# A change to a kernel

A Trainium2 kernel in Tile for eight cores. Each change is traced through the code before it is run; then its result is given, and at the end why.

## The inputs

From the reference program:

~~~python
D_MODEL = 1024
BATCH = 1
SEQ = 1024
DEPTH = 2
GRID_W = 64
CTX_LEN = 256
N_MIXERS = 3
N_HEADS = 16
N_KV_HEADS = 4
HEAD_DIM = D_MODEL // N_HEADS
Q_PER_KV = N_HEADS // N_KV_HEADS
QKV_DIM = (N_HEADS + 2 * N_KV_HEADS) * HEAD_DIM
ATTN_SCALE = HEAD_DIM ** -0.5
ROPE_THETA = 10000.0
BLOCK_Q = 128
WINDOW = 128
NA_WIN_H = 8
NA_WIN_W = 16
N_GROUPS = 4
EXPERTS_PER_GROUP = 8
N_EXPERTS = N_GROUPS * EXPERTS_PER_GROUP
TOP_K_IN_GROUP = 2
EXPERT_HIDDEN = D_MODEL // 2
MOE_BLOCK = 128
NORM_EPS = 1e-6
NEG_INF = -1e30
N_A_LAYERS = (DEPTH + N_MIXERS - 1) // N_MIXERS
N_B_LAYERS = (DEPTH + N_MIXERS - 2) // N_MIXERS
N_C_LAYERS = DEPTH // N_MIXERS
kernel_name = 'hybrid_dit_window_dense_natten_hmoe'
_drawn_inputs = setup_float32
def setup_float32(seed: int = 0) -> dict:
    key = jax.random.key(0)
    ks = jax.random.split(key, 24)
    def nrm(k, shape, s):
        return jax.random.normal(k, shape, jnp.float32) * s
    d, f, hd = D_MODEL, EXPERT_HIDDEN, N_HEADS * HEAD_DIM
    return {
        'x': nrm(ks[0], (BATCH, SEQ, d), 1.0),
        'c': nrm(ks[1], (BATCH, d), 1.0),
        'ctx': nrm(ks[2], (BATCH, CTX_LEN, d), 1.0),
        'c_ctx': nrm(ks[3], (d,), 1.0),
        'w_ada': nrm(ks[4], (DEPTH, d, 6 * d), 0.5 * d ** -0.5),
        'b_ada': nrm(ks[5], (DEPTH, 6 * d), 0.02),
        'g_attn': 1.0 + nrm(ks[6], (DEPTH, d), 0.05),
        'w_qkv': nrm(ks[7], (DEPTH, d, QKV_DIM), d ** -0.5),
        'w_o': nrm(ks[8], (DEPTH, hd, d), hd ** -0.5),
        'sink_a': nrm(ks[9], (N_A_LAYERS, N_HEADS), 1.0),
        'gq_b': 1.0 + nrm(ks[10], (N_B_LAYERS, HEAD_DIM), 0.05),
        'gk_b': 1.0 + nrm(ks[11], (N_B_LAYERS, HEAD_DIM), 0.05),
        'rpb_c': nrm(ks[12], (N_C_LAYERS, N_HEADS, 2 * NA_WIN_H - 1, 2 * NA_WIN_W - 1), 0.5),
        'g_ffn': 1.0 + nrm(ks[13], (DEPTH, d), 0.05),
        'w_group': nrm(ks[14], (DEPTH, d, N_GROUPS), d ** -0.5),
        'b_group': nrm(ks[15], (DEPTH, N_GROUPS), 0.01),
        'w_router': nrm(ks[16], (DEPTH, d, N_EXPERTS), d ** -0.5),
        'b_router': nrm(ks[17], (DEPTH, N_EXPERTS), 0.01),
        'w_gate': nrm(ks[18], (DEPTH, N_EXPERTS, d, f), d ** -0.5),
        'w_up': nrm(ks[19], (DEPTH, N_EXPERTS, d, f), d ** -0.5),
        'w_down': nrm(ks[20], (DEPTH, N_EXPERTS, f, d), f ** -0.5),
        'g_final': 1.0 + nrm(ks[21], (d,), 0.05),
    }
def setup_float32(seed=0):
    import zlib
    import numpy as np
    out = dict(_drawn_inputs(seed))
    spreads = {}
    factors = {'g_attn': 6.578,
     'sink_a': 8.0,
     'gq_b': 8.0,
     'gk_b': 8.0,
     'b_group': 8.0,
     'b_router': 6.091}
    for name, (base, spread) in spreads.items():
        noise = np.random.default_rng([zlib.crc32(name.encode()), seed]).standard_normal(out[name].shape)
        drawn = base * np.exp(spread * noise) if base else spread * noise
        out[name] = __import__('jax').numpy.asarray(drawn.astype(out[name].dtype))
    for name, factor in factors.items():
        out[name] = (out[name] * factor).astype(out[name].dtype)
    return out
def setup_inputs():
    return {k: jnp.asarray(v).astype(jnp.bfloat16) for k, v in setup_float32(0).items()}
~~~

## The kernel

This version passes the check below. Parts that the changes do not touch are left out, as marked.

~~~python
import numpy as np
import concourse.bass as bass
import concourse.tile as tile
from concourse.replica_groups import get_cc_xor_peer_info
from concourse import mybir
from concourse.mybir import ActivationFunctionType as AF, AluOpType as ALU, AxisListType as AX
dt = mybir.dt
BF, F16, F32, I32, U32 = dt.bfloat16, dt.float16, dt.float32, dt.int32, dt.uint32
RG = [list(range(8))]
CORES = ("core_a", "core_b", "hbm")
EPS = 1e-6
def input_shard_spec():
    return {
        "x": (None, CORES, None),
        "ctx": (None, CORES, None),
        "w_ada": (None, None, CORES),
        "b_ada": (None, CORES),
        "w_gate": (None, CORES, None, None),
        "w_up": (None, CORES, None, None),
        "w_down": (None, CORES, None, None),
    }
def _tables():
# ... lines 23 to 38 left out
    NEG = np.float32(-1e30)
# ... lines 40 to 53 left out
def kernel(tc, ins, outs):
# ... lines 55 to 61 left out
    V, S, G, T = nc.vector, nc.scalar, nc.gpsimd, nc.tensor
    def bc(ap, n):
        return ap.unsqueeze(len(ap.shape)).broadcast_to([*ap.shape, n])
    def bcm(ap, n):
        return ap.unsqueeze(1).broadcast_to([ap.shape[0], n, *ap.shape[1:]])
    def rowb(ap, n):
        return ap.broadcast_to([n, *ap.shape[1:]])
    from contextlib import ExitStack
    es = ExitStack()
    P = es.enter_context(tc.sbuf_pool(name="P", bufs=1))
    PS = es.enter_context(tc.psum_pool(name="PS", bufs=1))
    DR = es.enter_context(tc.tile_pool(name="DR", bufs=1, space=bass.MemoryType.DRAM))
    def psA(name="psA", dtype=F32):
        return PS.tile([128, 512 if dtype == F32 else 1024], dtype, name=name, tag="A", bufs=4)
    def psB(name="psB", dtype=F32):
        return PS.tile([128, 512 if dtype == F32 else 1024], dtype, name=name, tag="B", bufs=2)
    def psC(name="psC", dtype=F32):
        return PS.tile([128, 512 if dtype == F32 else 1024], dtype, name=name, tag="C", bufs=2)
    identf = P.tile([128, 128], F32, name="identf")
    G.memset(identf[:], 1.0)
    G.affine_select(identf[:], identf[:], pattern=[[-1, 128]], compare_op=ALU.is_equal, fill=0.0, base=0, channel_multiplier=1)
    ident16 = P.tile([128, 128], F16, name="ident16")
    V.tensor_copy(ident16[:], identf[:])
    identb = P.tile([128, 128], BF, name="identb")
    V.tensor_copy(identb[:], identf[:])
    onesb = P.tile([128, 128], BF, name="onesb")
    V.memset(onesb[:], 1.0)
    ones16 = P.tile([128, 128], F16, name="ones16")
    V.memset(ones16[:], 1.0)
    blk = P.tile([128, 128], BF, name="blk")
# ... lines 92 to 94 left out
    upper = P.tile([128, 128], F16, name="upper")
    G.memset(upper[:], 1.0)
    G.affine_select(upper[:], upper[:], pattern=[[1, 128]], compare_op=ALU.is_gt, fill=0.0, base=0, channel_multiplier=-1)
    epsc = P.tile([128, 1], F32, name="epsc")
    V.memset(epsc[:], EPS)
    iota_f = P.tile([128, 128], F32, name="iota_f")
    G.iota(iota_f[:], pattern=[[1, 128]], base=0, channel_multiplier=0, allow_small_or_imprecise_dtypes=True)
    iota16 = P.tile([128, 128], F16, name="iota16")
    V.tensor_copy(iota16[:], iota_f[:])
    pcol = P.tile([128, 1], F32, name="pcol")
    G.iota(pcol[:], pattern=[[0, 1]], base=0, channel_multiplier=1, allow_small_or_imprecise_dtypes=True)
    zt = P.tile([128, 1024], BF, name="zt")
    V.memset(zt[:], 0.0)
    zt16 = zt
    def warm(n):
        if n:
            wp = psC("warm")
            for _ in range(n):
                T.matmul(wp[:], onesb[:], zt[:, 0:512], start=True, stop=True)
    es.enter_context(tc.manual_schedule(engines={mybir.EngineType.SP}))
    rowsA = P.tile([44, 128], BF, name="rowsA")
    rowsB = P.tile([26, 128], BF, name="rowsB")
    dma = nc.sync.dma_start
    WE = P.tile([128, 5, 12288], BF, name="WE")
# ... lines 119 to 121 left out
    e64 = P.tile([128, 1], F16, name="e64")
    V.tensor_copy(e64[64:128], identf[64:128, 64:65])
    xT = P.tile([128, 8, 160], F32, name="xT")
    modT = P.tile([128, 2, 48, 2], F32, name="modT")
    vecs = P.tile([128, 72], F32, name="vecs")
    GA = P.tile([128, 2, 2, 8, 2], F32, name="GA")
    gfin = vecs[:, 60:68]
    cosin = P.tile([128, 2, 128], F32, name="cosin")
    masks = P.tile([128, 5, 128], BF, name="masks")
    sinkb = P.tile([128, 16], BF, name="sinkb")
    sinkc = P.tile([128, 4], BF, name="sinkc")
    rbias = P.tile([128, 2, 36], BF, name="rbias")
    wr = P.tile([128, 2, 8, 36], BF, name="wr")
    kdl = DR.tile([10, 128, 512], F16, name="kdl")
    kdc = DR.tile([8, 128, 128], F16, name="kdc")
    vdl = DR.tile([10, 128, 256], F16, name="vdl")
    vdc = [DR.tile([256, 256], F16, name=f"vdc{l}") for l in range(2)]
    NTs = [1280, 1024]
    hfds = [DR.tile([NTs[l] + 128, 1024], BF, name=f"hfd{l}") for l in range(2)]
    d2s = [DR.tile([NTs[l] + 128, 1024], BF, name=f"d2_{l}") for l in range(2)]
    def load_wqkv(l, part, gated=None):
        w = ins["w_qkv"][l].rearrange("(k p) f -> p k f", p=128)
        if part == 0:
            dma(out=wq[l][:, :, 1024:1536], in_=w[:, :, 1024:1536])
        else:
            for a in (0, 512):
                i = dma(out=wq[l][:, :, a:a + 512], in_=w[:, :, a:a + 512])
                if gated is not None and a == 0:
                    gate(i, gated)
    def load_wo(l, gated=None):
        w = ins["w_o"][l].rearrange("(k p) f -> p k f", p=128)
        for a in (0, 4):
            i = dma(out=wo_v[:, a:a + 4], in_=w[:, a:a + 4])
            if gated is not None and a == 0:
                gate(i, gated)
    def load_expert(l, e, gated=None, parts=(0, 1, 2)):
        for i in parts:
            k = 4 if i == 2 else 8
            d = dma(out=WE[:, e, 4096 * i:4096 * i + 4096].rearrange("p (k f) -> p k f", k=k), in_=ins[("w_gate", "w_up", "w_down")[i]][l, e].rearrange("(k p) f -> p k f", p=128))
            if gated is not None:
                gate(d, gated)
                gated = None
    def zero_fill(l):
        return dma(out=d2s[l][:].rearrange("(a p) f -> p a f", p=128), in_=bcm(zt[:], (NTs[l] + 128) // 128))
    def gate(inst, after):
        tc.add_manual_dep(inst.ins, after.ins.name, mybir.DependencyInfo(mybir.DependencyClass.Sync, mybir.DependencyReason.DATA), reason="gate")
    def lnexp_after(inst):
        with tc.issue_after(inst.ins):
            return S.preload_act_table_set("natural_log_exp_and_others")
    silh = P.tile([128, 8, 4], F16, name="silh")
    def mod_part(l):
# ... lines 173 to 177 left out
        msum = P.tile([128, 6, 4], F32, name=f"msum{l}")
        V.tensor_copy(msum[:], mp4)
        msend = P.tile([128, 6, 2], F32, name=f"msend{l}")
        V.tensor_tensor(msend[:], msum[:, :, 0:2], msum[:, :, 2:4], op=ALU.add)
        V.tensor_tensor(msend[:], msend[:], bc(vecs[:, 16 + 6 * l:22 + 6 * l], 2), op=ALU.add)
        with tc.collective(replica_groups=RG, shared_outs=[modT[:, l]], sems=1) as cc:
            (r,) = cc.sems
            inc = cc.remote_dma_broadcast_einops(modT[:, l].rearrange("p (r m) t -> p r (m t)", r=8), msend[:].rearrange("p a b -> p (a b)"), remote_sem=r, repeat="R p f -> S p R f")
            cc.wait_inc(r, inc, acquire=[modT[:, l]])
    def mod_ga(l):
        return V.scalar_tensor_tensor(GA[:, l, 0], modT[:, l, 8:16, :], 1.0, bc(vecs[:, 28 + 8 * l:36 + 8 * l], 2), op0=ALU.add, op1=ALU.mult)
    def mod_rest():
        mod_part(1)
        load_wo(0)
        pt = psC("pt_rowsB", BF)
        T.transpose(pt[:, 0:26], rowsB[:], identb[0:26, 0:26])
        V.tensor_copy(vecs[:, 44:70], pt[:, 0:26])
    with tc.sbuf_pool(name="ADA", bufs=1) as pa:
        S.preload_act_table_set("silu_and_others")
        xtok = pa.tile([128, 1024], BF, name="xtok")
        ctok = pa.tile([32, 1024], BF, name="ctok")
# ... lines 199 to 215 left out
        sil = pa.tile([128, 16], F32, name="sil")
# ... lines 217 to 228 left out
        rs0 = P.tile([128, 160], F32, name="rs0")
        st0 = pa.tile([128, 2, 2], F32, name="st0")
        sqt = pa.tile([128, 1024], BF, name="sqt")
        rp0 = psC("rp0")
        for t, (tok, n) in enumerate(((xtok, 128), (ctok, 32))):
            S.activation(sqt[0:n, :], tok[:], AF.Square, accum_out=st0[0:n, t, 0:1])
            with tc.issue_after(pre.ins):
                S.activation(st0[0:n, t, 1:2], st0[0:n, t, 0:1], AF.Ln, bias=epsc[0:n, 0:1], scale=1.0 / 1024)
                S.activation(st0[0:n, t, 0:1], st0[0:n, t, 1:2], AF.Exp, scale=-0.5)
            T.matmul(rp0[:, t * 128:t * 128 + n], st0[0:n, t, 0:1].broadcast_to([n, 128]), identf[0:n, 0:n], start=True, stop=True)
        V.tensor_copy(rs0[:], rp0[:, 0:160])
        mod_part(0)
# ... lines 241 to 252 left out
    def rstd_of(W, n, col=None):
        sq = W.tile([128, 8, 160], BF, name="sq", tag="sq")
# ... lines 255 to 270 left out
        ms = W.tile([128, 160], F32, name="ms", tag="ms")
        S.activation(ms[:, 0:n], ss[:, 0:n], AF.Ln, bias=epsc[:, 0:1], scale=1.0 / 1024)
        rs = W.tile([128, 160], F32, name="rs", tag="rs")
# ... lines 274 to 276 left out
    def norm_mod(W, l, j, n, out32, out16, rs=None):
        if rs is None:
            rs = rstd_of(W, n)
        xn = W.tile([128, 8, 160], F32, name="xn", tag="xn")
# ... lines 281 to 291 left out
                        last[eng] = (V if eng == "V" else G).tensor_scalar(dst[:, k, a:b], xn[:, k, a:b], GA[:, l, j, k, w:w + 1], modT[:, l, 24 * j + k, w:w + 1], op0=ALU.mult, op1=ALU.add)
            if out32 is not None:
                V.tensor_copy(out16[:, ks, 0:n], out32[:, ks, 0:n])
    dg = P.tile([128, 2, 8, 128], F16, name="dg")
    SHb = P.tile([128, 2, 1024], F16, name="SHb")
    wg = P.tile([128, 8, 2, 36], F32, name="wg")
    rconst = P.tile([128, 2, 36], F32, name="rconst")
    def router_prep(l):
        TT = 2 - l
        g0 = None
        wrf = P.tile([128, 8, 36], F16, name=f"wrf{l}", tag="wrf")
        G.tensor_copy(wrf[:], wr[:, l])
        shh = P.tile([128, 8, 2, 2], F16, name=f"shh{l}", tag="shh")
        V.tensor_copy(shh[:, :, :, 0], modT[:, l, 24:32, :])
        V.tensor_tensor(shh[:, :, :, 1], modT[:, l, 24:32, :], shh[:, :, :, 0], op=ALU.subtract)
        rc_ = psC("rconst")
        V.scalar_tensor_tensor(GA[:, l, 1], modT[:, l, 32:40, :], 1.0, bc(vecs[:, 44 + 8 * l:52 + 8 * l], 2), op0=ALU.add, op1=ALU.mult)
        for t in range(TT):
            for k in range(8):
                gi = G.tensor_scalar(dg[:, t, k, :], identf[:], GA[:, l, 1, k, t:t + 1], None, op0=ALU.mult)
                g0 = g0 or gi
            for half in range(2):
                sp = psA("shb")
                for k in range(4):
                    T.matmul(sp[:, k * 128:k * 128 + 128], shh[:, 4 * half + k, t, 0:1].broadcast_to([128, 128]), ident16[:], start=True, stop=True)
                S.activation(SHb[:, t, half * 512:half * 512 + 512], sp[:], AF.Copy)
            V.tensor_tensor(wg[:, :, t, :], wr[:, l], bc(GA[:, l, 1, :, t], 36), op=ALU.mult)
            for i in range(16):
                T.matmul(rc_[:, t * 36:t * 36 + 36], shh[:, i // 2, t, i % 2:i % 2 + 1].broadcast_to([128, 128]), wrf[:, i // 2, :], start=i == 0, stop=i == 15)
        V.tensor_tensor(rconst[:, 0:TT, :], rc_[:, 0:36 * TT].rearrange("p (t f) -> p t f", f=36), bcm(rbias[:, l, :], TT), op=ALU.add)
        return g0
    SHUF = [(i + 16) % 32 for i in range(32)]
    def slot3(off, shape, dtype=F16):
        n = int(np.prod(shape))
        v = WE[:, 3, off:off + n]
        v = v if dtype == BF else v.bitcast(dtype)
        return v if len(shape) == 1 else v.rearrange("p (a b) -> p a b", b=shape[1])
    def attention(l, after_kv, mid_att):
        W = es2.enter_context(tc.sbuf_pool(name=f"AT{l}", bufs=1, reuse_waits="tile"))
# ... lines 331 to 334 left out
        hh16 = W1.tile([128, 8, 160], F16, name="hh16")
        if l == 0:
            h = W1.tile([128, 8, 160], F32, name="h32", tag="h32")
            norm_mod(W1, l, 0, nT, h, hh16, rs0)
            hl16 = W1.tile([128, 8, 160], F16, name="hl16")
# ... lines 340 to 346 left out
        def proj_v(between=None):
            vl = (psA if l == 0 else psB)("vl")
            vc = (psA if l == 0 else psB)("vc")
            for k in range(8):
                if k == 3 and between is not None:
                    between()
                T.matmul(vl[:, 0:256], hh16[:, k, 0:128], wqkv[:, k, 1280:1536], start=k == 0, stop=k == 7)
            for k in range(8):
                T.matmul(vc[0:32, 0:256], hh16[:, k, 128:160], wqkv[:, k, 1280:1536], start=k == 0, stop=k == 7)
            V.tensor_copy(vsend[:, 0, :], vl[:, 0:256])
            S.activation(vsend[0:32, 1, :], vc[0:32, 0:256], AF.Copy)
        vsend = W.tile([128, 2, 256], F16, name="vsend")
        qs = W1.tile([128, 10, 160], F32, name="qs")
        groups = [(8, 9), (0, 1), (2, 3), (4, 5), (6, 7)]
        def proj(grp, only=None):
            nt = 160
            if not only:
                pend_proj[grp[0]] = psA("qk")[:, 0:480].rearrange("p (c t) -> p c t", t=160)
            p3 = pend_proj[grp[0]]
            for ci, c in enumerate(grp):
                if only is not None and ci != only:
                    continue
                for pi, pp in enumerate(parts):
                    for k in range(8):
                        T.matmul(p3[:, ci, 0:nt], wqkv[:, k, c * 128:(c + 1) * 128], pp[:, k, 0:nt],
                                 start=(k == 0 and pi == 0), stop=(k == 7 and pi == len(parts) - 1))
        pend_proj = {}
        def post(grp):
# ... lines 375 to 379 left out
            else:
                sq = W1.tile([128, 3, 160], BF, name="sqq", tag="sqq", bufs=2)
                S.activation(sq[:, 0:n, :], p3[:, 0:n, :], AF.Square)
                sp = psC("sp")
                T.matmul(sp[:, 0:n * 160], blk[:], sq[:, 0:n, :].rearrange("p c t -> p (c t)"), start=True, stop=True)
                ms = W1.tile([128, 480], F32, name="msq", tag="msq", bufs=2)
                S.activation(ms[:, 0:n * 160], sp[:, 0:n * 160], AF.Ln, bias=epsc[:, 0:1], scale=1.0 / 64)
                rq = W1.tile([128, 480], F32, name="rq", tag="rq", bufs=2)
                S.activation(rq[:, 0:n * 160], ms[:, 0:n * 160], AF.Exp, scale=-0.5)
                V.scalar_tensor_tensor(qs[:, c0:c0 + n, :].rearrange("p c t -> p (c t)"), p3[:, 0:n, :].rearrange("p c t -> p (c t)"), gqk[:, 0:1] if isq else gqk[:, 1:2], rq[:, 0:n * 160], op0=ALU.mult, op1=ALU.mult)
        qr = W1.tile([128, 10, 128], F32, name="qr", tag="h32")
        qt = W1.tile([128, 10, 128], F32, name="qt", tag="xn")
        def rope(c0, n, late=False):
            E = G if late else V
            a = qs[:, c0:c0 + n, 0:128]
            V.stream_shuffle(qt[:, c0:c0 + n, :], a, SHUF)
            (V if c0 == 8 else G).tensor_tensor(qr[:, c0:c0 + n, :], a, bcm(cosin[:, 0, :], n), op=ALU.mult)
            E.tensor_tensor(qt[:, c0:c0 + n, :], qt[:, c0:c0 + n, :], bcm(cosin[:, 1, :], n), op=ALU.mult)
            E.tensor_tensor(qr[:, c0:c0 + n, :], qr[:, c0:c0 + n, :], qt[:, c0:c0 + n, :], op=ALU.add)
# ... lines 399 to 408 left out
        vt = W.tile([128, nkb, 4, 65], F16, name="vt")
        G.memset(vt[:, :, :, 64:65], 1.0)
        if l == 0:
            K1 = W.tile([128, 3, 4, 128], F16, name="K1")
            K2 = W.tile([128, 3, 4, 128], F16, name="K2")
            kcr = W.tile([128, 8, 4, 32], F16, name="kcr")
            K1c = W.tile([128, 4, 256], F16, name="K1c")
            K2c = W.tile([128, 4, 256], F16, name="K2c")
            G.tensor_copy(K2[64:128].rearrange("p a g t -> p (a g t)"), e64[64:128].broadcast_to([64, 1536]))
            G.tensor_copy(K2c[64:128].rearrange("p g t -> p (g t)"), e64[64:128].broadcast_to([64, 1024]))
            Q1 = W.tile([128, 16, 128], F16, name="Q1")
            QP1 = W.tile([128, 16, 128], F16, name="QP1")
            QC1 = W.tile([128, 16, 32], F16, name="QC1")
            QC2 = W.tile([128, 16, 32], F16, name="QC2")
            Q2 = W.tile([128, 16, 128], F16, name="Q2")
            QP2 = W.tile([128, 16, 128], F16, name="QP2")
            for q2 in (Q2, QP2, QC2):
                G.memset(q2[64:128], 0.0)
            kls = W.tile([128, 4, 128], F16, name="kls")
            kcs = W.tile([128, 4, 32], F16, name="kcs")
            kl = kls[:].rearrange("p (c h) t -> p c h t", h=2)
            kc = kcs[:].rearrange("p (c h) t -> p c h t", h=2)
            ktmp = W1.tile([128, 2, 160], F16, name="ktmp")
            V.tensor_copy(ktmp[:, :, 0:128], qr[:, 8:10, :])
            S.activation(ktmp[:, :, 128:160], qs[:, 8:10, 128:160], AF.Copy)
            for half in range(2):
                sl = slice(half * 64, half * 64 + 64)
                S.activation(kc[0:64, :, half], ktmp[sl, :, 128:160], AF.Copy)
                S.activation(kl[0:64, :, half], ktmp[sl, :, 0:128], AF.Copy)
                V.tensor_tensor(kc[64:128, :, half], qs[sl, 8:10, 128:160], ktmp[sl, :, 128:160], op=ALU.subtract)
                V.tensor_tensor(kl[64:128, :, half], qr[sl, 8:10, :], ktmp[sl, :, 0:128], op=ALU.subtract)
            with tc.collective(replica_groups=RG, shared_outs=[kdl[1:9], kcr[:], vdl[1:9], vdc[0][:]], sems=2) as cc:
                r, r2 = cc.sems
                inc = cc.remote_dma_broadcast_einops(kdl[1:9], kls[:].rearrange("p g t -> p (g t)"), remote_sem=r, repeat="R p f -> S R p f")
                inc += cc.remote_dma_broadcast_einops(kcr[:].rearrange("p r g t -> p r (g t)"), kcs[:].rearrange("p g t -> p (g t)"), remote_sem=r, repeat="R p f -> S p R f")
                inc2 = cc.remote_dma_broadcast_einops(vdl[1:9], vsend[:, 0, :], remote_sem=r2, repeat="R p f -> S R p f")
                inc2 += cc.remote_dma_broadcast_einops(vdc[0][:].rearrange("(r p) f -> r p f", p=32), vsend[0:32, 1, :], remote_sem=r2, repeat="R p f -> S R p f")
                cc.wait_inc(r, inc, acquire=[kdl[1:9], kcr[:]])
                cc.wait_inc(r2, inc2, acquire=[vdl[1:9], vdc[0][:]])
            dma(out=K1[:].rearrange("p a g t -> p a (g t)"), in_=kdl[bass.ds(pid, 3)].rearrange("a p f -> p a f"))
            dma(out=K2[0:64].rearrange("p a g t -> p a (g t)"), in_=kdl[bass.ds(pid, 3), 0:64].rearrange("a p f -> p a f"))
            for j in range(3):
                dma(out=vt[:, j, :, 0:64], in_=vdl[bass.ds(pid + j, 1)].rearrange("a p (g d) -> (a p) g d", d=64))
        else:
            Q1 = W.tile([128, 16, 128], F16, name="Q1_1")
            QP1 = W.tile([128, 16, 128], F16, name="QP1_1")
            kall = W.tile([128, 8, 4, 160], F16, name="kall1")
            with tc.issue_after(last["G"].ins):
                G.tensor_copy(kall[64:128].rearrange("p r g t -> p (r g t)"), e64[64:128].broadcast_to([64, 5120]))
            with tc.issue_after(last["V"].ins):
                for q1 in (Q1, QP1):
                    V.memset(q1[64:128].rearrange("p h t -> p (h t)").bitcast(U32), 0)
            ksend = W.tile([64, 4, 160], F16, name="ksend1")
            kv = ksend[:].rearrange("p (c h) t -> p c h t", h=2)
            kdst = kall[0:64]
            with tc.manual_schedule(engines={mybir.EngineType.PE}), tc.collective(replica_groups=RG, shared_outs=[kdst, vt[:, 0:8, :, 0:64], vdc[1][:]], sems=2) as cc:
                r, r2 = cc.sems
                proj(groups[0])
                proj(groups[1], 0)
                post(groups[0])
                a = qs[:, 8:10, 0:128]
                V.stream_shuffle(qt[:, 8:10, :], a, SHUF)
                V.tensor_tensor(qr[:, 8:10, :], a, bcm(cosin[:, 0, :], 2), op=ALU.mult)
                V.tensor_tensor(qt[:, 8:10, :], qt[:, 8:10, :], bcm(cosin[:, 1, :], 2), op=ALU.mult)
                for half in range(2):
                    sl = slice(half * 64, half * 64 + 64)
                    S.activation(kv[:, :, half, 128:160], qs[sl, 8:10, 128:160], AF.Copy)
                    V.tensor_tensor(kv[:, :, half, 0:128], qr[sl, 8:10, :], qt[sl, 8:10, :], op=ALU.add)
                inc = cc.remote_dma_broadcast_einops(kdst.rearrange("p r g t -> p r (g t)"), ksend[:].rearrange("p g t -> p (g t)"), remote_sem=r, repeat="R p f -> S p R f")
                proj(groups[1], 1)
                proj(groups[2])
                post(groups[1])
                proj(groups[3])
                post(groups[2])
                proj(groups[4])
                post(groups[3])
                proj_v()
                inc2 = cc.remote_dma_broadcast_einops(vdc[1][:].rearrange("(r p) f -> r p f", p=32), vsend[0:32, 1, :], remote_sem=r2, repeat="R p f -> S R p f")
                inc2 += cc.remote_dma_broadcast_einops(vt[:, 0:8, :, 0:64], vsend[:, 0, :].rearrange("p (g d) -> p g d", d=64), remote_sem=r2, repeat="R p g d -> S p R g d")
                cc.wait_inc(r, inc, acquire=[kdst])
                cc.wait_inc(r2, inc2, acquire=[vt[:, 0:8, :, 0:64], vdc[1][:]])
            kc1 = W.tile([128, 4, 256], F16, name="kc1")
            kv_in.append(G.tensor_copy(kc1[:].rearrange("p g (r t) -> p g r t", t=32), kall[:, :, :, 128:160].rearrange("p r g t -> p g r t")))
        for j in range(2):
            dma(out=vt[:, nkb - 2 + j, :, 0:64], in_=vdc[l][j * 128:(j + 1) * 128, :].rearrange("p (g d) -> p g d", d=64))
        def prep(c0, late=False, steps=(0, 1)):
            cs = slice(c0, c0 + 2)
            if 0 in steps:
                rope(c0, 2, late)
            for half in range(2):
                sl = slice(half * 64, half * 64 + 64)
                if l == 0:
                    for src, q1, q2, a, n, eng in ((qr, Q1, Q2, 0, 128, G), (qs, QP1, QP2, 0, 128, G if late else V), (qs, QC1, QC2, 128, 160, G)):
                        if (q1 is Q1) not in steps:
                            continue
                        v1 = q1[:].rearrange("p (c h) t -> p c h t", h=2)
                        v2 = q2[:].rearrange("p (c h) t -> p c h t", h=2)
                        S.activation(v1[0:64, cs, half, :], src[sl, cs, a:n], AF.Copy)
                        if q1 is QP1:
                            S.activation(v1[64:128, cs, half, :], src[sl, cs, a:n], AF.Copy)
                        else:
                            V.tensor_copy(v1[64:128, cs, half, :], src[sl, cs, a:n])
                        eng.tensor_tensor(v2[0:64, cs, half, :], src[sl, cs, a:n], v1[sl, cs, half, :], op=ALU.subtract)
                else:
                    if 1 in steps:
                        S.activation(Q1[:].rearrange("p (c h) t -> p c h t", h=2)[0:64, cs, half, :], qr[sl, cs, 0:128], AF.Copy)
                    if 0 in steps:
                        G.tensor_copy(QP1[:].rearrange("p (c h) t -> p c h t", h=2)[0:64, cs, half, :], qs[sl, cs, 0:128])
        deferred = []
        pe_q = ExitStack()
        pe_q.enter_context(tc.manual_schedule(engines={mybir.EngineType.PE}))
        for gi, grp in enumerate(groups[1:]):
            c0 = grp[0]
            if l == 0:
                if gi + 3 < len(groups):
                    proj(groups[gi + 3])
                post(grp)
            if gi < 2:
                prep(c0)
            else:
                deferred.append(c0)
            if l == 0 and gi == 1:
                V.tensor_copy(K1c[:].rearrange("p g (r t) -> p g r t", t=32), kcr[:].rearrange("p r g t -> p g r t"))
                V.tensor_copy(K2c[0:64].rearrange("p g (r t) -> p g r t", t=32), kcr[0:64].rearrange("p r g t -> p g r t"))
        pe_q.close()
        after_kv()
        osb = slot3(0, (16, 64))
        oT = slot3(1024, (8, 160))
        nm_all = W.tile([128, 16], F16, name="nm_all")
        mxs = W.tile([128, 16, 3], F32, name="mxs")
        if l == 0:
            esk = W.tile([128, 16], F32, name="esk")
            V.tensor_copy(mxs[:, :, 2], sinkb[:])
        kc_ = K1c if l == 0 else kc1
        def push_rows(cols, dsts):
            n = 128 * len(cols)
            rp = psA("rp")
            for i, c in enumerate(cols):
                T.matmul(rp[:, i * 128:(i + 1) * 128], c.broadcast_to([128, 128]), ident16[:], start=True, stop=True)
            for dst in dsts:
                S.activation(dst, rp[64:65, 0:n].rearrange("p (a b) -> p a b", b=dst.shape[2]), AF.Copy)
        maxed, reduced = {}, []
        def s_steps(u):
            steps = []
            for hd in (2 * u, 2 * u + 1):
                for b in range(1 if l == 0 else 2):
                    def lat(hd=hd, b=b):
                        sp = psA("sp")
                        if l == 0:
                            T.matmul(sp[:, 0:384], Q1[:, hd, :], K1[:, :, u // 2, :], start=True, stop=True)
                            sm = slot3(2304 + 384 * (hd % 2), (384,), BF)
                            V.tensor_tensor_reduce(sm, sp[:, 0:384], masks[:, 0:3, :].rearrange("p a t -> p (a t)"), 1.0, -3e38, ALU.add, ALU.max, mxs[:, hd, 0:1])
                        else:
                            T.matmul(sp[:], Q1[:, hd, :], kall[:, 4 * b:4 * b + 4, u // 2, 0:128], start=True, stop=True)
                            reduced.append(V.tensor_reduce(mxs[:, hd, b:b + 1], sp[:], AX.X, ALU.max))
                    steps.append(lat)
            def ctxs():
                sp = psA("sp_ctx")
                for j in range(2):
                    T.matmul(sp[:, j * 256:j * 256 + 256], QP1[:, 2 * u + j, 0:128], kc_[:, u // 2, :], start=True, stop=True)
                V.tensor_reduce(mxs[:, 2 * u:2 * u + 2, 1 + l], sp[:].rearrange("p (h k) -> p h k", k=256), AX.X, ALU.max)
                us = slice(2 * u, 2 * u + 2)
                nm = nm_all[:, us]
                V.tensor_reduce(nm, mxs[:, us, :], AX.X, ALU.max)
                maxed[u] = V.tensor_scalar(nm, nm, -1.0, None, op0=ALU.mult)
            steps.append(ctxs)
            return steps
        def push(u):
            us = slice(2 * u, 2 * u + 2)
            cols = [nm_all[:, 2 * u + i:2 * u + i + 1] for i in range(2)]
            if l == 0:
                push_rows(cols, [Q2[64:65, us, :], QP2[64:65, us, :]])
                V.tensor_tensor(esk[:, us], sinkb[:, us], nm_all[:, us], op=ALU.add)
                S.activation(esk[:, us], esk[:, us], AF.Exp)
            else:
                push_rows(cols, [Q1[64:65, us, :], QP1[64:65, us, :]])
        banks = ((1, 3), (4, 0), (2,)) if l == 0 else tuple((2 * i, 2 * i + 1) for i in range(5))
        korder = [kb for bk in banks for kb in bk]
        pts = {}
        def t_steps(u):
            us = slice(2 * u, 2 * u + 2)
            g = u // 2
            pT = slot3((4352 if l == 0 else 2304) + u % 3 * nkb * 256, (nkb, 256))
            pts[u] = pT
            steps = []
            for bk in banks:
                def bank(bk=bk):
                    st = psB("st")
                    for j, kb in enumerate(bk):
                        o = st[:, j * 256:j * 256 + 256]
                        if l == 0:
                            lat = kb < 3
                            ks = slice((kb - 3) * 128, (kb - 2) * 128)
                            T.matmul(o, K1[:, kb, g, :] if lat else K1c[:, g, ks], (Q1 if lat else QP1)[:, us, :], start=True, stop=False)
                            T.matmul(o, K2[:, kb, g, :] if lat else K2c[:, g, ks], (Q2 if lat else QP2)[:, us, :], start=False, stop=kb not in (0, 2))
                            if kb in (0, 2):
                                T.matmul(o, identb[:], bcm(masks[:, 3 + kb // 2, :], 2), start=False, stop=True)
                        elif kb < 8:
                            T.matmul(o, kall[:, kb, g, 0:128], Q1[:, us, :], start=True, stop=True)
                        else:
                            T.matmul(o, kc1[:, g, (kb - 8) * 128:(kb - 7) * 128], QP1[:, us, :], start=True, stop=True)
                    i0 = korder.index(bk[0])
                    S.activation(pT[:, i0:i0 + len(bk), :].rearrange("p k t -> p (k t)"), st[:, 0:256 * len(bk)], AF.Exp)
                steps.append(bank)
            return steps
        def av(u):
            us = slice(2 * u, 2 * u + 2)
            pT = pts.pop(u)
            op = psC("op")
            o3 = op[:, 0:130].rearrange("p (h d) -> p h d", d=65)
            for hh in range(2):
                for i, kb in enumerate(korder):
                    T.matmul(o3[:, hh, :], pT[:, i, hh * 128:hh * 128 + 128], vt[:, kb, u // 2, :], start=i == 0, stop=i == nkb - 1)
            den = W.tile([128, 2], F32, name="den", tag="den", bufs=2)
            if l == 0:
                V.tensor_tensor(den[:], o3[:, :, 64], esk[:, us], op=ALU.add)
                V.reciprocal(den[:], den[:])
            else:
                V.reciprocal(den[:], o3[:, :, 64])
            V.tensor_tensor(osb[:, us, :], o3[:, :, 0:64], bc(den[:], 64), op=ALU.mult)
        def out_T(c):
            tp = psC("tp_o", F16)
            T.transpose(tp[:, 0:128], osb[:, 2 * c:2 * c + 2, :].rearrange("p h d -> p (h d)"), ident16[:])
            S.activation(oT[:, c, 0:128], tp[:, 0:128], AF.Copy)
        if l == 0:
            mc = W.tile([128, 4], F32, name="mc")
            nmc = W.tile([128, 4], F16, name="nmc")
            ec = W.tile([128, 4], F32, name="ec")
            pc = slot3(3072, (2, 512))
        def c_scores(gp):
            sp = psA("sp_cc")
            for j in range(2):
                g = 2 * gp + j
                T.matmul(sp[:, j * 256:j * 256 + 256], QC1[:, 4 * g:4 * g + 4, :], K1c[:, g, :], start=True, stop=True)
            V.tensor_reduce(mc[:, 2 * gp:2 * gp + 2], sp[:].rearrange("p (h k) -> p h k", k=256), AX.X, ALU.max)
            if gp == 1:
                V.tensor_tensor(mc[:], mc[:], sinkc[:], op=ALU.max)
                V.tensor_scalar(nmc[:], mc[:], -1.0, None, op0=ALU.mult)
        def c_push():
            push_rows([nmc[:, g:g + 1] for g in range(4)], [QC2[64:65, :, :]])
            V.tensor_tensor(ec[:], sinkc[:], nmc[:], op=ALU.add)
            S.activation(ec[:], ec[:], AF.Exp)
        def c_probs(gp):
            st = psB("st_c")
            for j2 in range(2):
                g = 2 * gp + j2
                for j in range(2):
                    ks = slice(j * 128, 128 + j * 128)
                    o = st[:, (2 * j2 + j) * 128:(2 * j2 + j) * 128 + 128]
                    T.matmul(o, K1c[:, g, ks], QC1[:, 4 * g:4 * g + 4, :], start=True, stop=False)
                    T.matmul(o, K2c[:, g, ks], QC2[:, 4 * g:4 * g + 4, :], start=False, stop=True)
            S.activation(pc[:, gp, :], st[:], AF.Exp)
        def c_av():
            op = psC("op_c")
            o3 = op[:, 0:260].rearrange("p (h d) -> p h d", d=65)
            for g in range(4):
                for j in range(2):
                    a = (2 * (g % 2) + j) * 128
                    T.matmul(o3[:, g, :], pc[:, g // 2, a:a + 128], vt[:, 3 + j, g, :], start=j == 0, stop=j == 1)
            dc = W.tile([128, 4], F32, name="dc")
            V.tensor_tensor(dc[:], o3[:, :, 64], ec[:], op=ALU.add)
            V.reciprocal(dc[:], dc[:])
            oc = slot3(4096, (4, 64))
            V.tensor_tensor(oc, o3[:, :, 0:64], bc(dc[:], 64), op=ALU.mult)
            return oc
        def c_out(oc):
            tp = psC("tp_c", F16)
            for g in range(4):
                T.transpose(tp[0:64, g * 128:(g + 1) * 128], oc[:, g, :], ident16[:])
            t4 = tp[0:64, 0:512].rearrange("p (c h t) -> p c h t", h=2, t=32)
            for half in range(2):
                V.tensor_copy(oT[half * 64:half * 64 + 64, :, 128:160], t4[:, :, half, :])
        ypb = []
        def yap(m):
            n = 3 if l == 0 else 4
            return ypb[m // n][:, (m % n) * nq:(m % n + 1) * nq]
        def wo_mm(c):
            if not ypb:
                ypb.extend(psA("yp") for _ in range(3 if l == 0 else 2))
            nb = 3 if l == 0 else 4
            for m in range(8):
                T.matmul(yap(m), wo_v[:, c, m * 128:(m + 1) * 128], oT[:, c, 0:nq], start=c == 0 and m % nb == 0, stop=c == 7 and (m % nb == nb - 1 or m == 7))
        with tc.manual_schedule(engines={mybir.EngineType.PE}):
            zero = s_steps(0)
            for s in zero[:2]:
                s()
            if l == 1:
                with tc.issue_after(reduced[-1].ins):
                    post(groups[4])
            for s in zero[2:]:
                s()
            first = s_steps(1)
            with tc.issue_after(maxed[0].ins) if l == 1 else ExitStack():
                for s in first[:3 + l]:
                    s()
                push(0)
                for s in first[3 + l:]:
                    s()
            extra = {}
            if l == 0:
                extra = {2: [lambda: c_scores(0), lambda: c_scores(1)], 3: [c_push], 4: [lambda: c_probs(0), lambda: c_probs(1)]}
            for u in range(8):
                if u < 2:
                    with tc.issue_after(maxed[u + 1].ins):
                        prep(deferred[u], True, (0,))
                if u in (1, 2):
                    with tc.issue_after(maxed[u + 1].ins):
                        prep(deferred[u - 1], True, (1,))
                a = t_steps(u)
                if l == 0 and u == 6:
                    c_out(oc)
                b = (s_steps(u + 2) if u + 2 < 8 else []) + extra.get(u, [])
                for i in range(max(len(a), len(b))):
                    if i < len(a):
                        a[i]()
                    if i < len(b):
                        b[i]()
                    if i == (1 if l == 0 else 3):
                        if u + 1 < 8:
                            push(u + 1)
                    if i == 1 and u > 1:
                        out_T(u - 2)
                    if u >= 6 and i < (2 if l == 0 and u == 6 else 3):
                        c = i + (0 if u == 6 else 2 if l == 0 else 3)
                        if c < 6 and not (u == 7 and c == 5):
                            wo_mm(c)
                    if i == 2:
                        if u > 0:
                            av(u - 1)
                        if l == 0 and u == 5:
                            oc = c_av()
                        if u in (2, 3):
                            mid_att(u)
            out_T(6)
            wo_mm(5)
            av(7)
            wo_mm(6)
            out_T(7)
            wo_mm(7)
        e1.close()
        for m in range(8):
            for a, b, w in [(0, 128, 0)] + ([(128, 160, 1)] if l == 0 else []):
                V.scalar_tensor_tensor(xT[:, m, a:b], yap(m)[:, a:b], modT[:, l, 16 + m, w:w + 1], xT[:, m, a:b], op0=ALU.mult, op1=ALU.add)
    def moe(l):
        NFL, FS = 2, 128
        NU = 10
        NB = 48
        W = es2.enter_context(tc.sbuf_pool(name=f"MO{l}", bufs=1, reuse_waits="tile"))
        TT = 2 if l == 0 else 1
        nT = 160 if l == 0 else 128
        NT = 8 * nT
        C = 10 if l == 0 else 8
        segs = [(0, 128), (128, 160)][:TT]
        hfd, d2 = hfds[l], d2s[l]
        L = W.tile([128, TT, 36], F32, name="L")
        V.memset(L[:], 0.0)
        lp = psC("lp")
        l3 = lp[:, 0:72].rearrange("p (t f) -> p t f", f=36)
        rsc = W.tile([128, TT, 2], F32, name="rsc")
        sq = W.tile([128, 8, 160], BF, name="sqm")
        xh = W.tile([128, 8, 160], F16, name="xh")
        ss = psC("ssm")
        htok = W.tile([128, TT, 1024], BF, name="htok")
        hps = [(t, half, b - a, (psA if t == 0 else psB)("hp")) for t, (a, b) in enumerate(segs) for half in range(2)]
        def logits(t, ks):
            a, b = segs[t]
            for k in ks:
                T.matmul(l3[0:b - a, t, :], xT[:, k, a:b], wg[:, k, t, :], start=k == 0, stop=k == 7)
        def squares(t):
            a, b = segs[t]
            for k in range(8):
                T.matmul(ss[0:b - a, t:t + 1], sq[:, k, a:b], onesb[:, 0:1], start=k == 0, stop=k == 7)
            S.activation(rsc[0:b - a, t, 1:2], ss[0:b - a, t:t + 1], AF.Ln, bias=epsc[0:b - a, 0:1], scale=1.0 / 1024)
            S.activation(rsc[0:b - a, t, 0:1], rsc[0:b - a, t, 1:2], AF.Exp, scale=-0.5)
        def turn(t, ks):
            a, b = segs[t]
            for k in ks:
                T.matmul(hps[2 * t + k // 4][3][0:b - a, k % 4 * 128:k % 4 * 128 + 128], xh[:, k, a:b], dg[:, t, k, :], start=True, stop=True)
        with tc.manual_schedule(engines={mybir.EngineType.PE}):
            parts = ((0, 3), (3, 6), (6, 8))
# ... lines 789 to 804 left out
        def write_htok(ts):
            for t, half, n, hp in hps:
                if t == ts:
                    cs = slice(half * 512, half * 512 + 512)
                    V.scalar_tensor_tensor(htok[0:n, t, cs], hp[0:n, :], rsc[0:n, t, 0:1], SHb[0:n, t, cs], op0=ALU.mult, op1=ALU.add)
        def finish_logits():
            for t, (a, b) in enumerate(segs):
                V.scalar_tensor_tensor(L[0:b - a, t, :], l3[0:b - a, t, :], rsc[0:b - a, t, 0:1], rconst[0:b - a, t, :], op0=ALU.mult, op1=ALU.add)
        finish_logits()
        TP = 128
        def wt(shape, name, dtype=F32):
            return W.tile(shape, dtype, name=name)
        m4 = wt([128, TT], "m4")
        V.tensor_reduce(m4[:], L[:, :, 0:4], AX.X, ALU.max)
        d4 = wt([128, TT, 4], "d4")
        V.tensor_tensor(d4[:], L[:, :, 0:4], bc(m4[:], 4), op=ALU.subtract)
        e4 = wt([128, TT, 4], "e4")
        S.activation(e4[:], d4[:], AF.Exp)
        pen = wt([128, TT, 4], "pen")
        V.tensor_scalar(pen[:], d4[:], 0.0, -1e30, op0=ALU.is_lt, op1=ALU.mult)
        lg = wt([128, TT, 4, 8], "lg")
        V.tensor_tensor(lg[:], L[:, :, 4:36].rearrange("p t (g e) -> p t g e", e=8), bc(pen[:], 8), op=ALU.add)
        write_htok(0)
        s4 = wt([128, TT], "s4")
        V.tensor_reduce(s4[:], e4[:], AX.X, ALU.add)
        t8 = wt([128, TT, 8], "t8")
        for t in range(TT):
            V.max(t8[:, t, :], lg[:, t].rearrange("p g e -> p (g e)"))
        ed = wt([128, TT], "ed")
        V.tensor_tensor(ed[:], t8[:, :, 1], t8[:, :, 0], op=ALU.subtract)
# ... lines 835 to 838 left out
        V.tensor_tensor(w1[:], w1[:], s4[:], op=ALU.mult)
        V.reciprocal(w1[:], w1[:])
        w2 = wt([128, TT], "w2")
        V.tensor_tensor(w2[:], w1[:], ed[:], op=ALU.mult)
# ... lines 843 to 851 left out
        gs = W.tile([128, C, 4], F32, name="gs")
        gc = W.tile([32, 8, 4], F32, name="gc")
# ... lines 854 to 872 left out
        p3 = pp[0:128, 0:C * 4].rearrange("p (c e) -> p c e", e=4)
        T.matmul(pp[0:128, 0:C * 4], upper[0:128, 0:128], M16[:].rearrange("p c e -> p (c e)"), start=True, stop=False)
        for c in range(C - 1):
            T.matmul(p3[:, c + 1:C, :], ones16[0:128, 0:128], bcm(M16[:, c, :], C - 1 - c), start=False, stop=c == C - 2)
# ... lines 877 to 888 left out
        idf = wt([128, C], "idf")
        G.iota(idf[:], pattern=[[128, C]], base=-NT, channel_multiplier=1, allow_small_or_imprecise_dtypes=True)
        V.tensor_tensor(tw[:, :, :, 0], bc(idf[:], 4), p3, op=ALU.subtract)
        G.tensor_copy(tw[:, :, :, 1], gs[:])
        G.tensor_tensor(tw[:, :, :, 2], gs[:], tw[:, :, :, 1], op=ALU.subtract)
# ... lines 894 to 905 left out
        def overflow_tables():
            V.tensor_tensor(ovc[:], bc(cnt[:], NU), bcm(thr[:], 4), op=ALU.is_gt)
            V.tensor_reduce(ov[:], ovc[:], AX.X, ALU.add)
            V.memset(ob[:, 0:1], 0.0)
            for e in range(4):
# ... lines 911 to 919 left out
            V.tensor_copy(tabi[:], tab[:])
            V.tensor_scalar(novi[:], ob[:, 4:5], float(NFL), 0.0, op0=ALU.subtract, op1=ALU.max)
        bcur = wt([128, 1], "bcur")
        G.memset(bcur[:], 0.0)
        ohs, ixs = [], []
        def lookup_static(e, U, nm):
            oh = U.tile([128, C, 128], F16, name="oh", tag="oh", bufs=2)
            ohs.append(V.tensor_tensor(oh[:], bc(ps16[:, :, e], 128), bcm(iota16[:], C), op=ALU.is_equal))
            return slots(oh, lambda c: tw[:, c, e, 0:3], U, nm)
        def lookup_float(bsc, U, nm, later=False):
            u = lambda shape, name, d=F32: U.tile(shape, d, name=name, tag=name + nm)
# ... lines 931 to 938 left out
            V.tensor_tensor(pr[:], pov[:], bcm(sel[:], C), op=ALU.mult)
            V.tensor_reduce(pf[:], pr[:], AX.X, ALU.add)
            b128 = u([128, 1], "b128")
            if isinstance(bsc, float):
# ... lines 943 to 948 left out
            V.tensor_tensor(pr[:], gs[:], bcm(sel[:], C), op=ALU.mult)
            V.tensor_reduce(wf[:], pr[:], AX.X, ALU.add)
            tf = u([128, C, 4], "tf", F16)
            V.tensor_tensor(tf[:, :, 0], idf[:], p16[:], op=ALU.subtract)
            V.tensor_copy(tf[:, :, 1], wf[:])
            V.tensor_tensor(tf[:, :, 2], wf[:], tf[:, :, 1], op=ALU.subtract)
            oh = U.tile([128, C, FS], F16, name="ohf", tag="ohf" + nm)
            V.tensor_tensor(oh[:], bc(p16[:], FS), bcm(iota16[:, 0:FS], C), op=ALU.is_equal)
            fin = lambda: slots(oh, lambda c: tf[:, c, 0:3], U, nm, FS)
            return fin if later else fin()
        slot_id = wt([128, 1], "slot_id")
        V.tensor_scalar(slot_id[:], pcol[:], float(NT), None, op0=ALU.add)
        def slots(oh, twc, U, nm, n=128):
            ip = psB("ip")
            for c in range(C):
                T.matmul(ip[0:n, 0:3], oh[:, c, 0:n], twc(c), start=c == 0, stop=c == C - 1)
            iu = U.tile([128, 1], U32, name="iu", tag="iu" + nm)
            V.tensor_scalar(iu[0:n], ip[0:n, 0:1], slot_id[0:n], None, op0=ALU.add)
            ix = U.tile([128, 1], F32, name="ix", tag="ix" + nm)
            ixs.append(V.tensor_reduce(ix[0:n], ip[0:n, 1:3], AX.X, ALU.add))
            xg = U.tile([128, 1024], BF, name="xg", tag="xg" + nm)
            gi = G.indirect_dma_start(out=xg[0:n], out_offset=None, in_=hfd[:], in_offset=bass.IndirectOffsetOnAxis(ap=iu[0:n, 0:1], axis=0))
            return iu, ix, xg, n, gi
        def trans(st, U, first=False):
            iu, ix, xg, n, _ = st
            tp = psC("tp_x", BF)
            for k in range(8):
                T.transpose(tp[:, k * n:(k + 1) * n], xg[0:n, k * 128:(k + 1) * 128], identb[0:n, 0:n])
            xe = U.tile([128, 1024], BF, name="xe", tag="xe", bufs=2)
            if first:
                S.activation(xe[:, 0:4 * n], tp[:, 0:4 * n], AF.Copy)
            else:
                V.tensor_copy(xe[:, 0:4 * n], tp[:, 0:4 * n])
            S.activation(xe[:, 4 * n:8 * n], tp[:, 4 * n:8 * n], AF.Copy)
            return xe
        def gate_up(st, ereg, xe, U, mid=None, late=None):
# ... lines 985 to 1009 left out
            sg = U.tile([128, 512], F32, name="sg", tag="sg", bufs=2)
            hid = U.tile([128, 512], BF, name="hid", tag="hid", bufs=2)
# ... lines 1012 to 1014 left out
            for a in range(0, 512, step):
                us = up[:, a:a + step] if a == 0 or late is None else ups[1][:, 0:step]
                V.tensor_tensor(hid[:, a:a + step], us, sg[:, a:a + step], op=ALU.mult)
            return hid, wv
        def hid_T(hk, st, U):
            n = st[3]
            tp = psC("tp_k", BF)
            hid = U.tile([128, 512], BF, name="hidT", tag="hidT")
            for m in range(4):
                T.transpose(tp[:, m * n:(m + 1) * n], hk[0:n, m * 128:(m + 1) * 128], identb[0:n, 0:n])
            for m in (0, 2):
                V.tensor_copy(hid[:, m * n:(m + 2) * n], tp[:, m * n:(m + 2) * n])
            return hid
        def down(hid, wv, st, U, last=False):
            iu, ix, xg, n, _ = st
            ys = U.tile([128, 1024], BF, name="ys", tag="ys", bufs=2)
            yps = [psA("yd"), psB("yd")]
            for ms in ((0, 1), (2, 3)) if last else (range(4),):
                for half in range(2):
                    for m in ms:
                        o = 8192 + m * 1024 + half * 512
                        T.matmul(yps[half][0:n, :], hid[:, m * n:(m + 1) * n], wv[:, o:o + 512], start=m == 0, stop=m == 3)
            S.activation(ys[0:n, 0:512], yps[0][0:n, :], AF.Copy, scale=ix[0:n])
            V.tensor_scalar(ys[0:n, 512:1024], yps[1][0:n, :], ix[0:n], None, op0=ALU.mult)
            return G.indirect_dma_start(out=d2[:], out_offset=bass.IndirectOffsetOnAxis(ap=iu[0:n, 0:1], axis=0), in_=ys[0:n], in_offset=None, compute_op=ALU.add)
# ... lines 1040 to 1042 left out
        with tc.manual_schedule(engines={mybir.EngineType.PE}):
            for e in range(2):
                with tc.issue_after(ixs[0].ins if e == 1 else mi.ins):
                    sts.append(lookup_static(e, WBk, f"s{e}"))
                warm((6, 3)[e])
            xes = {0: trans(sts[0], WBk, True)}
            for e in (2, 3):
                sts.append(lookup_static(e, WBk, f"s{e}"))
            with tc.issue_after(ohs[-1].ins):
                overflow_tables()
        with tc.manual_schedule(engines={mybir.EngineType.PE}):
# ... lines 1054 to 1058 left out
            def flush(last=False):
                hid, wv, st, dyn = pend.pop()
                return down(hid_T(hid, st, WBk) if dyn else hid, wv, st, WBk, last)
            for i in range(4 + NFL):
# ... lines 1063 to 1078 left out
                if i == 0:
                    fins = [lookup_float(float(b), WBk, f"f{b}", True) for b in range(NFL)]
                if pend:
                    flush()
                pend.append((hid, wv, st, not isinstance(jobs[i][1], int)))
            flush(True)
        nov = nc.values_load(novi[0:1, 0:1], min_val=0, max_val=40)
        V.memset(bcur[:], float(NFL))
# ... lines 1087 to 1094 left out
        W = es2.enter_context(tc.sbuf_pool(name=f"MC{l}", bufs=1, reuse_waits="tile"))
        rcs = [W.tile([128, TT, 8, 512], BF, name=f"rc{h}") for h in range(2)]
# ... lines 1097 to 1104 left out
        touch = W.tile([1, 2], F32, name="touch")
# ... lines 1106 to 1129 left out
    gqk = P.tile([128, 2], F32, name="gqk")
# ... lines 1131 to 1147 left out
        def mid_att(u):
            if u == 3:
                g0 = router_prep(l)
                if l == 0:
                    d2i = zero_fill(0)
                    gate(d2i, g0)
                    load_expert(0, 1)
                    load_expert(0, 2, None, (0, 1))
            elif l == 0:
                mod_rest()
                V.tensor_scalar(gqk[:, 0:1], vecs[:, 68:69], 0.125, None, op0=ALU.mult)
                V.tensor_copy(gqk[:, 1:2], vecs[:, 69:70])
# ... lines 1160 to 1166 left out
    with tc.sbuf_pool(name="FIN", bufs=1, reuse_waits="tile") as W:
        rs = rstd_of(W, 128)
        hb = W.tile([128, 8, 128], BF, name="hbfin")
        fo = W.tile([128, 1024], BF, name="fo")
        NQ = 4
# ... lines 1172 to 1197 left out
~~~

## The check

Each version is built for the chip and then run in the instruction-level simulator with its race detector on. The run must end, and the outputs must be finite and agree with the reference within bounds. A version can fail by a data race, a semaphore race, a deadlock, NaN or inf, wrong values, a read of memory that it has not written, or a refusal by the build. The simulator fills memory that was never written with NaN and refuses most reads of bytes that still belong to an earlier tile. Tile gives a tile its slot at its first write; tiles of one tag take their slots in the order in which the code first writes them, while other ready work may be reordered; a deadlock over slots is found when the kernel is built.

## Change 1, to the kernel above

~~~diff
--- before.py
+++ after.py
@@ -569,8 +569,7 @@
                 V.tensor_reduce(mxs[:, 2 * u:2 * u + 2, 1 + l], sp[:].rearrange("p (h k) -> p h k", k=256), AX.X, ALU.max)
                 us = slice(2 * u, 2 * u + 2)
                 nm = nm_all[:, us]
-                V.tensor_reduce(nm, mxs[:, us, :], AX.X, ALU.max)
-                maxed[u] = V.tensor_scalar(nm, nm, -1.0, None, op0=ALU.mult)
+                maxed[u] = V.tensor_reduce(nm, mxs[:, us, :], AX.X, ALU.max, negate=True)
             steps.append(ctxs)
             return steps
         def push(u):
@@ -622,10 +621,7 @@
             den = W.tile([128, 2], F32, name="den", tag="den", bufs=2)
             if l == 0:
                 V.tensor_tensor(den[:], o3[:, :, 64], esk[:, us], op=ALU.add)
-                V.reciprocal(den[:], den[:])
-            else:
-                V.reciprocal(den[:], o3[:, :, 64])
-            V.tensor_tensor(osb[:, us, :], o3[:, :, 0:64], bc(den[:], 64), op=ALU.mult)
+            V.tensor_tensor(osb[:, us, :], o3[:, :, 0:64], bc(den[:] if l == 0 else o3[:, :, 64], 64), op=ALU.divide)
         def out_T(c):
             tp = psC("tp_o", F16)
             T.transpose(tp[:, 0:128], osb[:, 2 * c:2 * c + 2, :].rearrange("p h d -> p (h d)"), ident16[:])
~~~

### Trace

1. The diff, hunk by hunk.
   - Hunk 1, `ctxs` in `s_steps`: the max over `mxs[:, us, :]` followed by a multiply by -1.0 on `nm` becomes one `tensor_reduce(..., negate=True)` into `nm_all[:, us]`, [128, 2] F16. `maxed[u]` now names that reduce.
   - Hunk 2, `av`: both reciprocals go. One `tensor_tensor` with `ALU.divide` writes `osb[:, us, :]` from `o3[:, :, 0:64]`. The divisor is `den` (SBUF) for l == 0 and `o3[:, :, 64]` (PSUM, tag C) for l == 1.

2. Hunk 1, values. Before, `nm` took the max rounded to F16, then the negated value was rounded to F16. Negation only flips the sign, so rounding the negated max once gives the same number. For u = 0, columns 0:2; for u = 3, 6:8; for u = 7, 14:16. The width is still [128, 2] from [128, 2, 3].

3. Does every column of `mxs` have a writer? For l == 0, column 0 comes from `tensor_tensor_reduce` in `lat`, column 1 from `mxs[:, 2 * u:2 * u + 2, 1 + l]`, and column 2 from `V.tensor_copy(mxs[:, :, 2], sinkb[:])`. For l == 1, b = 0 and 1 fill columns 0 and 1, and 1 + l = 2 fills the last. All three are written ahead of the reduce in program order, and Tile derives the semaphores from those accesses.

4. Who uses `maxed[u]`? `tc.issue_after(maxed[0].ins)` for l == 1 and `maxed[u + 1].ins` around `prep`. At u = 0 the code needs `maxed[1]`, set when `first` has run; at u = 1 it needs `maxed[2]`, set by `s_steps(2)` during iteration u = 0; at u = 2 it needs `maxed[3]`, set during u = 1. The handle exists each time and is still a Vector instruction. The readers of `nm`, `push_rows` and `esk`, see the final value because the only write is now the reduce. Removing the in-place multiply removes no wait anyone else used. Whether the reduce accepts `negate` is a builder keyword that the Trainium skill does not describe; nothing printed contradicts it.

5. Hunk 2, l == 0. `den` is written by `V.tensor_tensor(den[:], o3[:, :, 64], esk[:, us], op=ALU.add)`, then read as the divisor. Inputs of the divide: `o3[:, :, 0:64]` in PSUM, `bc(den[:], 64)` in SBUF, shapes [128, 2, 64] each. Only one PSUM tensor. The denominator is a sum of exponentials plus the sink term, as before, and a/b differs from a*(1/b) by rounding alone. The tag "den" keeps two bufs, with one read after one write per u.

6. Hunk 2, l == 1. `den = W.tile(...)` is still called but nothing writes or reads it. A slot is given at first write, so none is taken, and no unwritten byte is read.

7. Operands of the l == 1 divide. `op = psC("op")` is a PSUM tile, and `o3 = op[:, 0:130]` viewed [128, 2, 65]. in0 is `o3[:, :, 0:64]`, in1 is `bc(o3[:, :, 64], 64)`, a step-0 view of column 64 of that same bank, expanded to [128, 2, 64]. Is in1 a pointer scalar, which would be exempt? No: it varies with h and enters as the second tensor of `tensor_tensor`. So both tensor inputs lie in PSUM. The Trainium skill, in "PSUM — Partial Sum Buffer", allows a VectorE instruction at most one tensor input from PSUM, with the second read as zeros on silicon without an error.

8. Does printed code ever do this elsewhere? `V.scalar_tensor_tensor(L..., l3, rsc, rconst)` has one PSUM tensor, and `msum` is copied out of `mp4` before its halves are added. The removed `V.reciprocal(den[:], o3[:, :, 64])` moved the denominator to SBUF, so the old multiply kept one PSUM input. The diff drops exactly that move. The call is reached at l == 1 for u = 0 through 7.

9. How does it show? If the operand rule is checked when the instruction is made, the build stops at layer 1's first `av`. If it slips through and zeros are read, a division by zero yields inf or NaN in `osb`, then through `oT` and `wo_mm` into `xT`. The skill only fixes the silicon result, not the builder's check.

10. PSUM order: `av` still reads `op` after its matmuls, with one Vector reader instead of two at l == 1, so the tag C rotation only gets simpler.

11. Weighing: hunk 1 holds up. The l == 1 divide breaks an operand rule on every schedule. A refusal when the kernel is built comes before any run, so that is the expected first failure; inf or NaN in the run is the second possibility.

Verdict before the run: the build refuses it (chance of passing: 14 in 100).

### Result

The version was refused by the build.

~~~text
AssertionError: tensor_tensor: in0 and in1 cannot both be in PSUM; an instruction reads at most one non-scalar input from PSUM (copy one to SBUF first)
~~~

## Why change 1 failed

Another version passed the same check. Against the failing version:

~~~diff
--- before.py
+++ after.py
@@ -621,7 +621,10 @@
             den = W.tile([128, 2], F32, name="den", tag="den", bufs=2)
             if l == 0:
                 V.tensor_tensor(den[:], o3[:, :, 64], esk[:, us], op=ALU.add)
-            V.tensor_tensor(osb[:, us, :], o3[:, :, 0:64], bc(den[:] if l == 0 else o3[:, :, 64], 64), op=ALU.divide)
+                V.reciprocal(den[:], den[:])
+            else:
+                V.reciprocal(den[:], o3[:, :, 64])
+            V.tensor_tensor(osb[:, us, :], o3[:, :, 0:64], bc(den[:], 64), op=ALU.mult)
         def out_T(c):
             tp = psC("tp_o", F16)
             T.transpose(tp[:, 0:128], osb[:, 2 * c:2 * c + 2, :].rearrange("p h d -> p (h d)"), ident16[:])
~~~

The message names `tensor_tensor` with in0 and in1 both in PSUM. The changed line in `av` is `V.tensor_tensor(osb[:, us, :], o3[:, :, 0:64], bc(den[:] if l == 0 else o3[:, :, 64], 64), op=ALU.divide)`. `o3` is a view of `op = psC("op")`, a tile of the PSUM pool `PS`. For l == 0 the divisor is `den`, an SBUF tile, so there is one PSUM input. For l == 1 the divisor is column 64 of the same `o3`, broadcast to 64 values per head. That is a full second tensor input, not a scalar, so both inputs lie in PSUM. Neither the call with `den` nor hunk 1's `tensor_reduce` fits the message.

The rule comes from the message, and the Trainium skill's PSUM page states the same limit of one tensor input from PSUM for a VectorE instruction.

The repair restores `V.reciprocal(den[:], o3[:, :, 64])`, which reads one PSUM input and leaves its result in SBUF, and multiplies by `bc(den[:], 64)`. This cures the fault, since the final multiply again takes a single PSUM operand. The repair also returns the l == 0 branch to reciprocal and multiply, although the message does not touch that branch. The merged negate of hunk 1 stays in the version that passed.

On a chip. The build refuses this version, so no program exists and nothing reaches a chip.

The trace in hindsight. The forecast was right. Step 7 decided it: it found that `bc(o3[:, :, 64], 64)` enters as the second tensor and is no pointer scalar. Step 8 rightly named the removed `V.reciprocal(den[:], o3[:, :, 64])` as the move into SBUF. Step 9 left open whether the rule is checked when the instruction is made; the message settles that it is. Its second branch, zeros read and then inf or NaN, was not run. Step 4 left open whether the reduce accepts `negate`; the passing version keeps that call, so it builds and passes. The l == 0 divide of step 5 was not run, as the repair drops that divide too.

To carry over. When a copy or reciprocal out of PSUM is folded into a following VectorE `tensor_tensor`, check on every branch which memory each of the two tensor inputs then lies in; at most one may be PSUM.
